# A change to a kernel

A Trainium2 kernel in raw Bass. Each change is traced through the code before it is run; then its result is given, and at the end why.

## The inputs

From the reference program:

~~~python
D_MODEL = 2048
BATCH = 1
SEQ = 256
DEPTH = 1
F32 = jnp.float32
MIX_WIDTH = D_MODEL
N_MIXERS = 4
GROUP_WIDTH = MIX_WIDTH // N_MIXERS
SWA_HEADS = 8
SWA_KV_HEADS = 2
SWA_HEAD_DIM = GROUP_WIDTH // SWA_HEADS
WINDOW = 128
SWA_BLOCK = 128
CONV_CH = GROUP_WIDTH
CONV_WIDTH = 31
MLA_HEADS = 4
MLA_Q_LORA = 512
MLA_KV_LORA = 256
MLA_NOPE = 128
MLA_ROPE = 64
MLA_V = GROUP_WIDTH // MLA_HEADS
MLA_QBLK = 128
ROPE_THETA = 10000.0
SSM_CH = GROUP_WIDTH
SSM_GROUP_IN = 16
SSM_GROUPS = SSM_CH // SSM_GROUP_IN
SSM_STATE = 64
DT_MIN = 0.001
DT_MAX = 0.1
REL_BUCKETS = 32
REL_MAX_DIST = 128
MEM_TOKENS = 256
XA_HEADS = 4
XA_HEAD_DIM = 128
N_EXPERT_GROUPS = 4
EXPERTS_PER_GROUP = 8
N_EXPERTS = N_EXPERT_GROUPS * EXPERTS_PER_GROUP
EXPERT_TOPK = 2
EXPERT_FF = 512
EXPERT_BLOCK = 256
NORM_EPS = 1e-6
NEG_INF = -1e30
IN_WIDTH = sum(IN_SPLITS)
kernel_name = 'hybrid_parallel_heads_hmoe_trunk'
~~~

The reference program's inputs, by name, type and shape:

~~~text
x: float32 [1, 256, 2048]
mem: float32 [1, 256, 2048]
rel_bias: float32 [32, 8]
ln_mix_g: float32 [1, 2048]
w_in: float32 [1, 2048, 3136]
swa_qn_g: float32 [1, 64]
swa_kn_g: float32 [1, 64]
swa_sinks: float32 [1, 8]
conv_dw_w: float32 [1, 31, 512]
conv_dw_b: float32 [1, 512]
conv_ln_g: float32 [1, 512]
conv_ln_b: float32 [1, 512]
conv_pw_w: float32 [1, 512, 512]
conv_pw_b: float32 [1, 512]
mla_qa_g: float32 [1, 512]
mla_kva_g: float32 [1, 256]
mla_wq_b: float32 [1, 512, 768]
mla_wkv_b: float32 [1, 256, 1024]
mla_qn_nope_g: float32 [1, 128]
mla_qn_rope_g: float32 [1, 64]
mla_kn_nope_g: float32 [1, 128]
mla_kn_rope_g: float32 [1, 64]
ssm_a_re: float32 [1, 32, 64]
ssm_a_im: float32 [1, 32, 64]
ssm_log_dt: float32 [1, 32]
ssm_b_re: float32 [1, 32, 64, 16]
ssm_b_im: float32 [1, 32, 64, 16]
ssm_c_re: float32 [1, 32, 16, 64]
ssm_c_im: float32 [1, 32, 16, 64]
ssm_d: float32 [1, 512]
ssm_glu_w: float32 [1, 512, 512]
ssm_glu_b: float32 [1, 512]
mix_out_g: float32 [1, 2048]
w_out: float32 [1, 2048, 2048]
ln_cross_g: float32 [1, 2048]
mem_ln_g: float32 [1, 2048]
xa_wq: float32 [1, 2048, 512]
xa_wk: float32 [1, 2048, 512]
xa_wv: float32 [1, 2048, 512]
xa_qn_g: float32 [1, 128]
xa_kn_g: float32 [1, 128]
xa_wo: float32 [1, 512, 2048]
ln_moe_g: float32 [1, 2048]
moe_w_group: float32 [1, 2048, 4]
moe_b_group: float32 [1, 4]
moe_w_expert: float32 [1, 2048, 32]
moe_b_expert: float32 [1, 32]
moe_w_gate: float32 [1, 32, 2048, 512]
moe_w_up: float32 [1, 32, 2048, 512]
moe_w_down: float32 [1, 32, 512, 2048]
~~~

## The kernel

This version passes the check below. Parts that the changes do not touch are left out, as marked.

~~~python
from contextlib import ExitStack
import numpy as np
import concourse.bass as bass
from concourse import mybir
F32 = mybir.dt.float32
F32R = mybir.dt.float32r
I32 = mybir.dt.int32
U32 = mybir.dt.uint32
ALU = mybir.AluOpType
ACT = mybir.ActivationFunctionType
AX = mybir.AxisListType
P = 128
T = 256
TT = T // P
D = 2048
KD = D // P
# ... lines 17 to 19 left out
NEG = -1e30
SWA_H, SWA_KV, SWA_D = 8, 2, 64
CONV_W = 31
MLA_H, NOPE, ROPE = 4, 128, 64
QK_D = NOPE + ROPE
# ... lines 25 to 31 stand in the diff
SLOTS = 32
COLS = 4
TABLE = 2 * T // SLOTS + 2
MAIN = 2
PIECE = 2048
# ... lines 37 to 44 left out
for _n, _w in (("ident", 128), ("flip", 128), ("ones", 128), ("ltri", 128), ("causal", 256), ("cmask", 128), ("slot", 128),
               ("rev", 32), ("rev_group", 32), ("cos", 64), ("sin", 64), ("eps", 1), ("extra", 1), ("own", 1)):
# ... lines 47 to 51 left out
def constants():
# ... lines 53 to 69 left out
    put("cos", np.cos(ang).reshape(TT, P, 32).transpose(1, 0, 2).reshape(P, 64))
    put("sin", np.sin(ang).reshape(TT, P, 32).transpose(1, 0, 2).reshape(P, 64))
# ... lines 72 to 76 left out
    large = 16 + (np.log(np.maximum(dist, 1).astype(np.float32) / 16) / np.log(128 / 16) * 16).astype(np.int32)
    bucket = np.where(d0 < 16, d0, np.minimum(large, 31))
    oh = np.zeros((N_BUCKET + 1, BIAS_W), np.float32)
    oh[bucket[ok], m[ok]] = 1.0
    oh[N_BUCKET, ~ok] = NEG
# ... lines 82 to 92 stand in the diff
    t += ["cm", "sqT0", "sqT1", "skT", "sl00", "sl01", "gs3", "cv", "sl10", "sl11", "sl12", "sl13"]
    t += ["qnT0", "qnT1", "qrT0", "qrT1", "knT0", "knT1", "krT", "ml0", "ml10", "ml11"]
    t += ["sp00", "sp01", "so0", "pw0", "pw1", "kxT0", "kxT1", "mp0", "mo0", "mp10", "mp11", "mo1"]
    t += ["sp10", "sp11", "sp12", "sp13", "so1", "gs1", "gs2", "gs0"]
# ... lines 97 to 103 left out
TASKS = task_order()
TASK_NO = {name: i for i, name in enumerate(TASKS)}
IN_COLS = {"u": (2624, 512), "za": (768, 512), "zg": (1280, 512), "cq": (1792, 512), "ckv": (2304, 320),
           "sq": (0, 512), "skv": (512, 256)}
WO_ORDER = (3, 1, 2, 0)
def piece_order():
    w = [(g, q) for g in ("u", "za", "zg", "cq", "ckv", "sq", "skv") for q in range(4)]
# ... lines 111 to 118 left out
LAST_USE = {"u": "u1", "za": "za1", "zg": "zg1", "cq": "cq1", "ckv": "ckv1", "sq": "sq1", "skv": "skv1",
            "wqb": "mq11", "wkvb": "mkv11", "xv": "xv1", "glu": "glu1", "xk": "xk1", "pw": "pw1", "wo0": "wo01",
            "wo1": "wo11", "wo2": "wo21", "wo3": "wo31", "xq": "xq1"}
PIECE_NO = {key: i for i, key in enumerate(PIECES)}
# ... lines 123 to 141 left out
SEMS = [
    "psum_filled", "psum_drained", "act_order", "dve_order", "pool_order",
# ... lines 144 to 153 left out
def trunk(nc, inp, const_d, bucket_d, out):
    ctx = ExitStack()
    with ctx:
        def sb(name, shape, dt=F32, stack=ctx):
            return stack.enter_context(nc.sbuf_tensor(name, shape, dt))
# ... lines 159 to 163 left out
        bank = [ctx.enter_context(nc.psum_tensor(f"bank{i}", [P, 512], F32)) for i in range(8)]
# ... lines 165 to 171 left out
        ring = sb("ring", [P, RING * PIECE])
# ... lines 173 to 178 left out
        SM = sb("small", [P, 320])
        GK = sb("gain_cols", [P, 6 + KD])
        BC = sb("row_bcast", [P, 172])
        front = ExitStack()
        HT = sb("hT", [P, KD, T], stack=front)
        OT = sb("oT", [P, KD, T], stack=front)
        XN = sb("xn_tok", [P, D], stack=front)
        GB = sb("gain_rows", [P, D], stack=front)
        UT = sb("uT", [P, GC, T], stack=front)
        ZP = sb("z_padded", [P, GC, T + CONV_W - 1], stack=front)
        CKV = sb("ckv", [P, TT, 320], stack=front)
        KNT = sb("knT", [P, MLA_H, T], stack=front)
        KRT = sb("krT", [P, T], stack=front)
        SQ = sb("sq_tok", [P, TT, GW], stack=front)
# ... lines 193 to 207 stand in the diff
        SL0, SL1, PT0, PT1 = HF[:, 0:1024], HF[:, 1024:3072], HF[:, 3072:4096], L0
        PT = scr[:, 2048:4096]
        BT = scr[:, 4096:6144].rearrange("p (h j) -> p h j", h=SWA_H)
        CQ = scr[:, 6144:7168].rearrange("p (t n) -> p t n", t=TT)
        QRT = scr[:, 6144:7168].rearrange("p (h t) -> p h t", h=MLA_H)
        CQT = scr[:, 7168:8192].rearrange("p (k t) -> p k t", k=4)
# ... lines 214 to 221 stand in the diff
        KD2 = flat(OT[:, 2:4, :]).rearrange("p (t v n) -> p t v n", t=TT, v=SWA_KV)
        ZG = OT[:, 8:12, :]
        BDm = flat(OT[:, 0:4, :]).rearrange("p (c n) -> p c n", c=2)
        CMm = flat(OT[:, 4:8, :]).rearrange("p (c n) -> p c n", c=2)
# ... lines 226 to 235 stand in the diff
        ZT = ZP[:, :, 0:T]
        VX = GB[:, 0:1024].rearrange("p (m n) -> p m n", m=2)
        KX = GB[:, 1024:2048].rearrange("p (m n) -> p m n", m=2)
        KXT = UT
        GB2 = scr[:, 2048:4096]
        QX = scr[:, 4096:5120].rearrange("p (t n) -> p t n", t=TT)
        QXT = scr[:, 5120:6144].rearrange("p (k t) -> p k t", k=4)
        XL = scr[:, 6144:8192].rearrange("p (n h w) -> p n h w", n=TT, h=XA_H)
        XPT = scr[:, 8192:10240].rearrange("p (n i q) -> p n i q", n=TT, i=8)
        XOT = scr[:, 10240:11264].rearrange("p (k t) -> p k t", k=4)
# ... lines 246 to 260 left out
        WR = Y[:, 0, 1024:1024 + KD * 36].rearrange("p (k n) -> p k n", k=KD)
        RB = Y[:, 1, :]
        chosen = RT[:, 0:64].rearrange("p (t e) -> p t e", t=TT)
        RL = RT[:, 128:200].rearrange("p (t n) -> p t n", t=TT)
        tab_at = TASK_NO["tab"] % 8
        others = [bank[(tab_at + 1 + i) % 8] for i in range(7)]
# ... lines 267 to 270 left out
        def wait_task(eng, name):
            eng.wait_ge(s["psum_drained"], TASK_NO[name] + 1)
        def wait_turn(eng, name):
            eng.wait_ge(s["psum_drained"], TASK_NO[name])
        def wait_filled(eng, name):
            eng.wait_ge(s["psum_filled"], TASK_NO[name] + 1)
        class Steps:
            def __init__(self, eng, order):
                self.eng, self.order, self.count = eng, order, {}
            def sent(self, ins, sem=None):
                sem = sem or self.order
                self.count[sem] = self.count.get(sem, 0) + 1
                ins.then_inc(s[sem], 1)
                return sem, self.count[sem]
            def link(self, ins, sem=None):
                sem, n = self.sent(ins, sem)
                self.eng.wait_ge(s[sem], n)
# ... lines 288 to 334 left out
        def _(sp):
            def sp_load(dst, src, sem):
                sp.dma_start(dst, src).then_inc(s[sem], 16)
# ... lines 338 to 343 left out
            for i, key in enumerate(PIECES):
                if i >= FRONT_RING:
                    wait_filled(sp, LAST_USE[PIECES[i - FRONT_RING][0]])
                src, _, _ = piece_source(key)
                sp.dma_start(piece_view(key), src).then_inc(slot_in[i % FRONT_RING], 16)
# ... lines 349 to 362 left out
                if key == ("cq", 0):
                    wait_filled(sp, "ssmC1")
# ... lines 365 to 435 left out
        def _(pool):
            def load(dst, src, sem):
                pool.dma_start(dst, src).then_inc(s[sem], 16)
# ... lines 439 to 453 left out
            load(GK[:, 6:22], inp["ln_moe_g"][0].rearrange("(p k) -> p k", k=KD), "rows_in")
        @block.tensor
        def _(pe):
            task = [0]
            def fill(name, cols=512, parts=P):
                assert TASKS[task[0]] == name, (name, TASKS[task[0]])
                if task[0] >= 8:
                    pe.wait_ge(s["psum_drained"], task[0] - 7)
                task[0] += 1
                return bank[(task[0] - 1) % 8][0:parts, 0:cols]
# ... lines 464 to 468 left out
            def transposes(name, ins, parts=P, cols=P):
                b = fill(name, cols=len(ins) * cols, parts=parts)
                for i, a in enumerate(ins):
                    mm = pe.transpose(b[:, cols * i:cols * i + cols], a, ident[0:a.shape[0], 0:a.shape[0]])
                filled(mm)
            def model_transposes(prefix, tt, src):
                v = src.rearrange("p (f k) -> p k f", k=KD)
                for q in range(4):
                    transposes(f"{prefix}{tt}{q}", [v[:, 4 * q + i, :] for i in range(4)])
            def token_major(name, pieces, lhs, tt, n, cols, at=0):
                b = fill(name, cols=cols)
                chunks = [(key, c) for key in pieces for c in range(piece_source(key)[1])]
                for i, (key, c) in enumerate(chunks):
                    if c == 0:
                        arrived(key)
                    mm = pe.matmul(b, lhs(i)[:, P * tt:P * tt + P], piece_view(key)[:, c, at:at + cols],
# ... lines 485 to 494 stand in the diff
                            arrived(key)
                        mm = pe.matmul(b[:, T * f:T * f + T], piece_view(key)[:, c, a:a + P], rhs(i),
                                       start=i == 0, stop=i == n - 1)
                filled(mm)
            def hT(i):
                return HT[:, i, :]
            def b_products(js):
                for j in js:
                    q, jj = j % 4, j // 4
                    b = fill(f"bu{j}")
                    for c in range(2):
                        mm = pe.matmul(b[:, T * c:T * c + T], BL[32 * q:32 * q + 32, c, jj, :],
                                       UT[32 * q:32 * q + 32, jj, :], start=True, stop=True)
                    filled(mm)
# ... lines 509 to 518 stand in the diff
            for tt in range(TT):
                pe.wait_ge(s["xn"], tt + 1)
                model_transposes("xT", tt, xn_of[tt])
# ... lines 522 to 530 stand in the diff
            filled(pe.transpose(b[:, TAPS:TAPS + NROW], VR[0:NROW, P:2 * P], ident[0:NROW, 0:NROW]))
            pe.wait_ge(s["bias_in"], 32)
            pe.wait_ge(s["zeroed"], 1)
# ... lines 534 to 563 stand in the diff
                model_transposes("mT", tt, xn_of[tt])
            wait_task(pe, "mT13")
            for g in ("xv", "xk"):
                for tt in range(TT):
                    token_major(f"{g}{tt}", [(g, q) for q in range(4)], hT, tt, KD, 512)
            pe.wait_ge(s["gelu"], 1)
            for i in range(2):
                feature_major(f"glu{i}", [("glu", 0)], lambda k: OT[:, 12 + k, :], 2 * i, GC)
            pe.wait_ge(s["cq_n"], 1)
            for tt in range(TT):
                v = CQ[:, tt, :].rearrange("p (f k) -> p k f", k=4)
# ... lines 575 to 579 left out
            for tt in range(TT):
                for g in range(2):
                    b = fill(f"mq{tt}{g}", cols=384)
# ... lines 583 to 588 left out
            for tt in range(TT):
                for g in range(2):
                    b = fill(f"mkv{tt}{g}")
# ... lines 592 to 757 left out
            def route_quarter(n, c):
                wait_task(pe, f"hT{n}{c}")
                if c == 0:
                    pe.wait_ge(s["router_w"], 1)
                    pe.wait_ge(s["psum_drained"], TASK_NO[f"rl{n}"] - 7)
# ... lines 763 to 771 left out
            pe.wait_ge(s["psum_drained"], TASK_NO["xq1"] - 7)
# ... lines 773 to 831 left out
            def gate_up(f, b, i, at, arrived_at, slots):
# ... lines 833 to 837 left out
                pieces = [moe_slot(slot) for slot in slots]
# ... lines 839 to 956 left out
        def _(act):
            st = Steps(act, "act_order")
            task = [0]
            act.dma_start(K[:, :], const_d).then_inc(s["const_in"], 16)
            def drain(name, dst, view=None, cols=512, parts=P, func=ACT.Copy, scale=1.0, bias=None):
                assert TASKS[task[0]] == name, (name, TASKS[task[0]])
                act.wait_ge(s["psum_filled"], task[0] + 1)
                src = bank[task[0] % 8][0:parts, 0:cols]
                src = src if view is None else view(src)
                task[0] += 1
                if bias is None:
                    ins = nc.scalar.activation(dst, src, func, scale=scale)
                else:
                    ins = nc.scalar.activation(dst, src, func, bias=bias, scale=scale)
                ins.then_inc(s["psum_drained"], 1)
            def drain_parts(name, parts):
# ... lines 973 to 976 left out
                for i, (dst, src, kw) in enumerate(parts):
# ... lines 978 to 980 left out
                    else:
                        ins.then_inc(s["psum_drained"], 1)
            def four(n):
                return lambda b: b.rearrange("p (k t) -> p k t", k=n)
            def mean_square(src, junk, at, sem):
                st.link(nc.scalar.activation(junk, src, ACT.Square, scale=float(D) ** -0.5,
                                             accum_out=SM[:, at:at + 1]), sem)
            def memory_square(i):
                for h in range(2):
                    st.link(nc.scalar.activation(flat(KNT[:, :, :]), xn_of[i][:, 1024 * h:1024 * h + 1024], ACT.Square,
                                                 scale=float(D) ** -0.5,
                                                 accum_out=SM[:, 272 + 2 * i + h:273 + 2 * i + h]),
                            "mem_sq" if h else None)
            def drain_model(prefix, tt):
                for q in range(4):
                    drain(f"{prefix}{tt}{q}", HT[:, 4 * q:4 * q + 4, P * tt:P * tt + P], four(4))
            def exps(scores, n, w, base, sem):
                for i in range(n):
                    ins = nc.scalar.activation(scores[:, w * i:w * i + w], scores[:, w * i:w * i + w], ACT.Exp,
                                               bias=SM[:, 224 + base + i:225 + base + i],
                                               accum_out=SM[:, 240 + base + i:241 + base + i])
                    st.link(ins, sem if i == n - 1 else None)
# ... lines 1003 to 1008 left out
            act.wait_ge(s["ssm_in"], 16 * 7)
            st.link(nc.scalar.activation(SM[0:SSM_TILES, 2:4], SM[0:SSM_TILES, 0:2], ACT.Exp), "step_size")
            act.wait_ge(s["lam_in"], 1)
            st.link(nc.scalar.activation(SR[:, 4, :], SR[:, 2, :], ACT.Exp))
# ... lines 1013 to 1034 stand in the diff
            for i in range(2):
# ... lines 1036 to 1045 stand in the diff
            for tt in range(TT):
                drain(f"sq{tt}", SQ[:, tt, :])
            act.wait_ge(s["dist_out"], 16)
            for tt in range(TT):
                drain(f"skv{tt}", SKV[:, tt, :], cols=256)
            drain("y1", OT[:, 14:16, :], four(2))
# ... lines 1052 to 1054 left out
            st.link(nc.scalar.activation(L0[:, 0:1024], L0[:, 0:1024], ACT.Tanh, scale=0.7978845608028654), "gelu_th")
            for g, dst in (("xv", VX), ("xk", KX)):
                for tt in range(TT):
                    drain(f"{g}{tt}", dst[:, tt, :])
            for i in range(2):
                drain_parts(f"glu{i}", [(UT[:, 2 * i + f, :], lambda b, f=f: b[:, T * f:T * f + T],
                                         dict(func=ACT.Tanh, scale=0.5, bias=SM[:, 153 + 2 * i + f:154 + 2 * i + f]))
                                        for f in range(2)])
            act.wait_ge(s["rows_in"], 16 * 8)
            for tt in range(TT):
                drain_parts(f"cqT{tt}", [(CQT[:, k, P * tt:P * tt + P], lambda b, k=k: b[:, P * k:P * k + P],
                                          dict(func=ACT.Copy, scale=GK[:, k:k + 1])) for k in range(4)])
            drain_parts("ckvT", [(CKVT[:, k, :], lambda b, k=k: b[:, T * k:T * k + T],
                                  dict(func=ACT.Copy, scale=GK[:, 4 + k:5 + k])) for k in range(2)])
            for tt in range(TT):
                for g in range(2):
                    drain(f"mq{tt}{g}", MQ[:, tt, 384 * g:384 * g + 384], cols=384)
# ... lines 1072 to 1074 left out
            def root_mean_square(name, dst):
                drain(name, dst, cols=T, func=ACT.Sqrt, scale=1.0 / GW, bias=const("eps"))
            drain("cm", RG[:, 0, :], cols=T, scale=1.0 / GW)
            for tt in range(TT):
                drain(f"sqT{tt}", SQT[:, :, P * tt:P * tt + P], four(4), scale=SM[:, 152:153])
            drain("skT", SKT[:, :, :].rearrange("p v (t q) -> p t v q", t=TT),
# ... lines 1081 to 1090 left out
            for tt in range(TT):
                drain(f"qnT{tt}", QNT[:, :, P * tt:P * tt + P], four(4), scale=col("mla_qn_nope_g"))
            for tt in range(TT):
                drain(f"qrT{tt}", QRT[0:64, :, P * tt:P * tt + P], four(4), parts=64)
            for tt in range(TT):
                drain(f"knT{tt}", KNT[:, :, P * tt:P * tt + P], four(4), scale=col("mla_kn_nope_g"))
            drain("krT", KRT[0:64, :], cols=T, parts=64)
            mla_scale = float(QK_D) ** -0.5
            for i, name in enumerate(("ml0", "ml10", "ml11")):
                drain(name, L0[:, 512 * i:512 * i + 512], scale=mla_scale)
            drain("sp00", PT0[:, 0:512])
            drain("sp01", PT0[:, 512:1024])
            drain("so0", OT[:, 0:4, 0:P], four(4))
# ... lines 1104 to 1116 left out
            for m in range(2):
                drain(f"kxT{m}", KXT[:, :, P * m:P * m + P], four(4), scale=col("xa_kn_g"))
            drain("mp0", PT[:, 0:512])
            drain("mo0", OT[:, 8:12, 0:P], four(4))
            drain("mp10", PT[:, 512:1024])
            drain("mp11", PT[:, 1024:1536])
            drain("mo1", OT[:, 8:12, P:T], four(4))
            for i in range(4):
                drain(f"sp1{i}", PT1[:, 512 * i:512 * i + 512])
            drain("so1", OT[:, 0:4, P:T], four(4))
# ... lines 1127 to 1138 left out
            def drain_query(n):
                wait_turn(act, f"qxT{n}")
                drain(f"qxT{n}", QXT[:, :, P * n:P * n + P], four(4), scale=col("xa_qn_g"))
            def drain_scores(n):
                wait_turn(act, f"xl{n}0")
                for i in range(2):
                    drain(f"xl{n}{i}", XL[:, n, 2 * i:2 * i + 2, :], four(2), scale=float(P) ** -0.5)
# ... lines 1146 to 1148 left out
            def drain_values(n):
                wait_turn(act, f"xp{n}0")
                for i in range(2):
                    drain(f"xp{n}{i}", XPT[:, n, 4 * i:4 * i + 4, :], four(4))
                drain(f"xo{n}", XOT[:, :, P * n:P * n + P], four(4))
            def drain_turned(n, c):
                wait_turn(act, f"hT{n}{c}")
                drain(f"hT{n}{c}", HT[:, 4 * c:4 * c + 4, P * n:P * n + P], four(4))
            def quarter_square(n, c):
                wait_task(act, f"co{c}{n}")
                st.link(nc.scalar.activation(XGS[:, :], X[:, n, 512 * c:512 * c + 512], ACT.Square,
                                             scale=float(D) ** -0.5,
# ... lines 1161 to 1165 left out
            def group_exps(tt):
                act.wait_ge(s["g_parts"], tt + 1)
                part = RB[:, 8 * tt:8 * tt + 8]
                nc.scalar.activation(part[:, 0:4], part[:, 0:4], ACT.Exp, accum_out=part[:, 6:7]).then_inc(s["g_exp"], 1)
                nc.scalar.activation(part[:, 4:5], part[:, 4:5], ACT.Exp).then_inc(s["g_exp"], 1)
# ... lines 1171 to 1190 left out
            drain("rl0", RL[:, 0, :], cols=36)
# ... lines 1192 to 1207 left out
            drain("cnt", RT[:, 320:352], cols=32)
# ... lines 1209 to 1212 left out
            def block_middle(f, b):
                act.wait_ge(f["at_filled"], tally(b, 1, 1))
                act.wait_ge(f["mixed"], tally(b, 2, 0))
                nc.scalar.activation(flat(SWT[:, :, :]), turn_bank[:, 256:512], ACT.Copy).then_inc(f["at_out"], 1)
# ... lines 1217 to 1219 left out
                nc.scalar.activation(TH[:, :, :], gate_t, ACT.Tanh, scale=0.5).then_inc(f["gate_th"], 1)
# ... lines 1221 to 1224 left out
            drain("tab", RT[:, 480:480 + 2 * TABLE], cols=2 * TABLE)
# ... lines 1226 to 1249 left out
        def _(dve):
            st = Steps(dve, "dve_order")
            link = st.link
            v = nc.vector
            def bc(ap, shape):
                return ap.to_broadcast(shape)
            def rsqrt(r):
                a, y, w = (SM[:, o:o + r] for o in (160, 176, 192))
# ... lines 1258 to 1264 left out
            def root_column(at):
                a, y, w = SM[:, 160:161], SM[:, 176:177], SM[:, 192:193]
                link(v.tensor_scalar(a, SM[:, at:at + 1], EPS, None, ALU.add))
# ... lines 1268 to 1273 left out
            def model_norm(dst, src, gain, at, sem):
                y, scale = root_column(at)
                link(v.tensor_scalar(y, y, scale, None, ALU.mult))
                link(v.scalar_tensor_tensor(dst, src, y, gain, ALU.mult, ALU.mult), sem)
            def head_norm(src, tmp, r, d, sem=None):
                t = tmp[:, 0:r * d].rearrange("p (r d) -> p r d", r=r)
                link(v.tensor_tensor(t, src, src, ALU.mult))
                link(v.tensor_reduce(SM[:, 160:160 + r], t, AX.X, ALU.add))
                link(v.tensor_scalar(SM[:, 160:160 + r], SM[:, 160:160 + r], 1.0 / d, EPS, ALU.mult, ALU.add))
# ... lines 1283 to 1292 stand in the diff
            for tt in range(TT):
                dve.wait_ge(s["mean_sq"], tt + 1)
                model_norm(xn_of[tt], X[:, tt, :], GB[:, :], 144 + tt, "xn")
            dve.wait_ge(s["ssm_in"], 16 * 7)
            dve.wait_ge(s["step_size"], 1)
            dt = bc(SM[0:SSM_TILES, 2:4].unsqueeze(2), [SSM_TILES, 2, 64])
            def row(r):
                return SR[:, r, :]
            def grouped(r):
                return SR[:, r, :].rearrange("p (g n) -> p g n", g=2)
# ... lines 1303 to 1305 left out
            link(v.tensor_scalar(row(5), row(3), 1.0 / (2.0 * np.pi), magic, ALU.mult, ALU.add))
            link(v.tensor_scalar(row(5), row(5), magic, None, ALU.subtract))
            link(v.scalar_tensor_tensor(row(3), row(5), -6.28125, row(3), ALU.mult, ALU.add))
            link(v.scalar_tensor_tensor(row(3), row(5), -(2.0 * np.pi - 6.28125), row(3), ALU.mult, ALU.add))
            link(v.tensor_scalar(row(3), row(3), 3.1415925, -3.1415925, ALU.min, ALU.max), "lam_in")
# ... lines 1311 to 1333 stand in the diff
                shape = [P, 4, 2, 64]
                out4 = CMm[:, c, :].rearrange("p (j g n) -> p j g n", j=4, g=2)
                link(v.tensor_tensor(out4, bc(c_raw[:, c, 0:256].rearrange("p (j n) -> p j n", j=4).unsqueeze(2), shape),
                                     bc(const("cmask").rearrange("p (g n) -> p g n", g=2).unsqueeze(1), shape),
# ... lines 1338 to 1344 stand in the diff
                                             b_raw[:, 1, 0:256].rearrange("p (j i) -> p j i", i=16)),
                            (bc(fac_r.unsqueeze(2), bs), bc(fac_i.unsqueeze(2), bs)), bt[2], bs)
            for c in range(2):
                for g in range(2):
# ... lines 1349 to 1391 stand in the diff
                link(v.tensor_tensor(SM[:, 146 + i:147 + i], SM[:, 272 + 2 * i:273 + 2 * i],
                                     SM[:, 273 + 2 * i:274 + 2 * i], ALU.add))
                model_norm(xn_of[i], xn_of[i], GB[:, :], 146 + i, "mem_n")
# ... lines 1395 to 1401 stand in the diff
            wait_task(dve, "ckv1")
            head_norm(CKV[:, :, 0:256], APT, TT, 256, "ckv_n")
            def rope(x, heads, TMP):
                sh = [P, TT, heads, 32]
                cos, sin = (bc(const(n).rearrange("p (t f) -> p t f", t=TT).unsqueeze(2), sh) for n in ("cos", "sin"))
# ... lines 1407 to 1409 left out
                link(v.tensor_tensor(a, x1, cos, ALU.mult))
                link(v.tensor_tensor(b, x2, sin, ALU.mult))
                link(v.tensor_tensor(c, x1, sin, ALU.mult))
                link(v.tensor_tensor(d, x2, cos, ALU.mult))
                link(v.tensor_tensor(x1, a, b, ALU.subtract))
# ... lines 1415 to 1417 left out
            head_norm(kr, APT, TT, 64)
            link(v.tensor_tensor(kr, kr, bc(BC[:, 72:136].unsqueeze(1), [P, TT, 64]), ALU.mult))
            link(rope(kr.unsqueeze(2), 1, APT))
            wait_task(dve, "sq1")
            link(v.tensor_scalar(SM[:, 152:153], col("swa_qn_g"), float(SWA_D) ** -0.5, None, ALU.mult))
            link(v.tensor_scalar(SM[:, 153:157], PR[:, TAPS + ROW["ssm_glu_b"]:TAPS + ROW["ssm_glu_b"] + 4], 0.5, None,
                                 ALU.mult))
            head_norm(flat(SQ[:, :, :]).rearrange("p (r n) -> p r n", n=SWA_D), APT, TT * SWA_H, SWA_D, "sq_n")
            wait_task(dve, "y1")
# ... lines 1427 to 1449 left out
            za = ZP[:, :, CONV_W - 1:]
# ... lines 1451 to 1453 left out
            for w in range(CONV_W):
                for c in range(GC):
# ... lines 1456 to 1458 left out
                    else:
                        dve.wait_ge(s["conv_part"], GC * (w - 1) + c + 1)
                        ins = v.scalar_tensor_tensor(acc[:, c, :], z, tap, acc[:, c, :], ALU.mult, ALU.add)
# ... lines 1462 to 1491 left out
            def row_maximum(scores, n, w, base, sem, sink=None):
# ... lines 1493 to 1497 left out
                link(v.tensor_scalar(neg, m, -1.0, None, ALU.mult), sem)
            def normalise(scores, n, w, base, sem):
# ... lines 1500 to 1502 left out
                link(v.tensor_tensor(p3, p3, bc(sums.unsqueeze(2), [P, n, w]), ALU.mult), sem)
# ... lines 1504 to 1554 left out
            def add_residual(name, tt, n):
# ... lines 1556 to 1558 left out
                v.tensor_tensor(x, x, bank[TASK_NO[name] % 8][:, :], ALU.add).then_inc(s["psum_drained"], 1)
# ... lines 1560 to 1592 left out
            def first_best(x, n):
                top, at, t = take(1), take(1), take(n)
# ... lines 1595 to 1598 left out
            def choose(tt):
# ... lines 1600 to 1605 left out
                for k, x in enumerate((in_g, rest)):
                    top, at = first_best(x, N_EXP)
# ... lines 1608 to 1613 left out
            def group_parts(tt, g_top, tops):
                part = RB[:, 8 * tt:8 * tt + 8]
                link(v.tensor_scalar(part[:, 0:4], RL[:, tt, 0:4], g_top, None, ALU.subtract))
                link(v.tensor_tensor(part[:, 4:5], tops[1], tops[0], ALU.subtract), "g_parts")
            def place_tokens(tt):
                wait_turn(dve, f"pos{tt}")
                wait_filled(dve, f"pos{tt}")
                v.scalar_tensor_tensor(posm[:, tt, :], bank[TASK_NO[f"pos{tt}"] % 8][:, 0:32], 1.0, chosen[:, tt, :],
                                       ALU.add, ALU.mult).then_inc(s["psum_drained"], 1)
                wait_task(dve, f"pos{tt}")
            def token_weights(tt, marks):
                dve.wait_ge(s["g_exp"], 2 * tt + 2)
                part = RB[:, 8 * tt:8 * tt + 8]
# ... lines 1627 to 1646 left out
            for tt in range(TT):
# ... lines 1648 to 1662 left out
                y, scale = root_column(150 + tt)
# ... lines 1664 to 1669 left out
                ins = v.scalar_tensor_tensor(RL[:, tt, :], logits, RS[:, tt:tt + 1], BC[:, 136:172], ALU.mult, ALU.add)
                if tt == 0:
                    link(ins)
                else:
                    ins.then_inc(s["psum_drained"], 1)
# ... lines 1675 to 1684 left out
            def drain_cols(f, b, at):
# ... lines 1686 to 1719 left out
            def add(f, b, tt, first=False):
                dve.wait_ge(f["mixed"], tally(b, 2, tt + 1))
                for c in range(COLS):
                    y = Y[:, tt, 512 * c:512 * c + 512]
                    x = X[:, tt, 512 * c:512 * c + 512] if first else y
                    ins = v.tensor_tensor(y, x, mix[c][:, :], ALU.add)
# ... lines 1726 to 1730 left out
            with dve.Fori(1, n_reg) as i:
                e = dve.value_load(blk_e[0:1, bass.ds(i - 1, 1)], min_val=0, max_val=N_EXP - 1)
                at = off[:, bass.ds(i - 1, 1)]
                dve.wait_ge(head["x_rows"], tally(i, 1, 0))
                dve.wait_ge(head["at_filled"], tally(i, 1, 0))
                for tt in range(TT):
                    v.tensor_scalar(PD[:, tt:tt + 1], posm[:, tt, bass.ds(e, 1)], at, None,
                                    ALU.subtract).then_inc(s["over_part"], 1)
# ... lines 1739 to 1780 left out
def kernel(**inputs):
# ... lines 1782 to 1790 left out
    for name, a in zip(("const", "bucket"), constants()):
        arrays[f"in_{name}_dram"] = a
        fixed.append(nc.dram_tensor(f"in_{name}_dram", a.shape, F32, kind="ExternalInput").ap())
# ... lines 1794 to 1797 left out
~~~

## The check

Each version is built for the chip and then run in the instruction-level simulator with its race detector on. The run must end, and the outputs must be finite and agree with the reference within bounds. A version can fail by a data race, a semaphore race, a deadlock, NaN or inf, wrong values, a read of memory that it has not written, or a refusal by the build. The simulator fills memory that was never written with NaN and refuses most reads of bytes that still belong to an earlier tile.

## Change 1, to the kernel above

~~~diff
--- before.py
+++ after.py
@@ -25,7 +25,8 @@
 XA_H = 4
 SSM_TILES = 16
 HALF = SSM_TILES // 2
-SCAN_L = 16
+CHUNK = 64
+CHUNKS = T // CHUNK
 N_GROUPS, PER_GROUP = 4, 8
 N_EXP = N_GROUPS * PER_GROUP
 FF = 512
@@ -82,11 +83,11 @@
     return c, oh
 def task_order():
     t = [f"xT{tt}{q}" for tt in range(TT) for q in range(4)]
-    t += ["u0", "u1", "ssmP", "params", "bias", "za0", "ssmB0", "ssmB1", "ssmC0", "ssmC1"]
+    t += ["u0", "ssmP", "u1", "ssmB0", "ssmB1", "ssmC0", "ssmC1", "params", "bias"]
     t += [f"bu{j}" for j in range(HALF)]
-    t += ["za1", "zg0", "zg1", "cq0", "y0"]
+    t += ["za0", "za1", "zg0", "zg1", "y0"]
     t += [f"bu{j}" for j in range(HALF, SSM_TILES)]
-    t += ["cq1", "ckv0", "ckv1", "sq0", "sq1", "skv0", "skv1", "y1"]
+    t += ["cq0", "cq1", "ckv0", "ckv1", "sq0", "sq1", "skv0", "skv1", "y1"]
     t += [f"mT{tt}{q}" for tt in range(TT) for q in range(4)]
     t += ["xv0", "xv1", "xk0", "xk1", "glu0", "glu1"]
     t += ["cqT0", "cqT1", "ckvT", "mq00", "mq01", "mq10", "mq11", "mkv00", "mkv01", "mkv10", "mkv11"]
@@ -193,15 +194,15 @@
         SKV = sb("skv_tok", [P, TT, 256], stack=front)
         SQT = sb("sqT", [P, GC, T], stack=front)
         SKT = sb("skT", [P, SWA_KV, T], stack=front)
-        PW = sb("lam_powers", [P, 2, SSM_TILES, SCAN_L], stack=front)
+        RG = sb("conv_rows", [P, 2, T], stack=front)
         BL = sb("ssm_b_lhs", [P, 2, 4, P], stack=front)
         CL = sb("ssm_c_lhs", [P, 2, 4, P], stack=front)
         front.close()
         def flat(ap):
             return ap.rearrange("p a b -> p (a b)")
         scr = ring[:, FRONT_RING * PIECE:RING * PIECE]
-        XS = scr[:, 0:4096].rearrange("p (c j k l) -> p c j k l", c=2, j=HALF, k=SCAN_L)
-        XSt = scr[:, 0:4096].rearrange("p (c j t) -> p c j t", c=2, j=HALF)
+        XS = scr[:, 0:4096].rearrange("p (n c j k) -> p c j n k", c=2, j=HALF, k=CHUNK)
+        XSn = scr[:, 0:4096].rearrange("p (n w) -> p n w", n=CHUNKS)
         APT = scr[:, 4096:6144]
         L0 = scr[:, 0:2048]
         HF = flat(HT[:, :, :])
@@ -214,8 +215,10 @@
         QNT = CQT
         MQ = scr[:, 8192:9728].rearrange("p (t n) -> p t n", t=TT)
         MKV = scr[:, 9728:11776].rearrange("p (t n) -> p t n", t=TT)
-        T1 = scr[:, 11776:12032].rearrange("p (c j k) -> p c j k", c=2, j=HALF)
-        T2 = scr[:, 12032:12288].rearrange("p (c j k) -> p c j k", c=2, j=HALF)
+        UNIT = scr[:, 8192:10240].rearrange("p (c j k) -> p c j k", c=2, j=SSM_TILES)
+        DECAY = scr[:, 10240:12288].rearrange("p (h c j k) -> p h c j k", h=2, c=2, j=HALF)
+        T1 = SM[:, 288:304].rearrange("p (c j) -> p c j", c=2)
+        T2 = SM[:, 304:320].rearrange("p (c j) -> p c j", c=2)
         XNO = flat(OT[:, 0:8, :])
         xn_of = [XN[:, :], XNO]
         CKVT = OT[:, 0:2, :]
@@ -226,10 +229,10 @@
         b_raw = flat(OT[:, 12:14, :]).rearrange("p (c n) -> p c n", c=2)
         c_raw = flat(OT[:, 14:16, :]).rearrange("p (c n) -> p c n", c=2)
         SR = flat(SQT[:, :, :]).rearrange("p (r n) -> p r n", r=8)[0:SSM_TILES]
+        SR2 = flat(SKT[:, :, :]).rearrange("p (r n) -> p r n", r=4)[0:SSM_TILES]
         VR = flat(SQ[:, :, :])
         DSB = flat(SKV[:, :, :])[0:SWA_H, 0:BIAS_W]
         SQG = CL[:, :, :, :].rearrange("p a b c -> p (a b c)").rearrange("p (k t) -> p k t", k=GC)
-        RG = PW[:, :, :, :].rearrange("p a b c -> p (a b c)").rearrange("p (r t) -> p r t", r=2)
         SQ2 = KNT
         SQ0 = XN[:, 1024:2048].rearrange("p (k t) -> p k t", k=GC)
         RG2 = BL[:, :, :, :].rearrange("p a b c -> p (a b c)").rearrange("p (r t) -> p r t", r=4)
@@ -485,10 +488,17 @@
                                    start=i == 0, stop=i == n - 1)
                 filled(mm)
                 return mm
-            def feature_major(name, pieces, rhs, first, n):
-                b = fill(name)
+            def feature_major(name, pieces, rhs, first, n, between=None):
+                if between is None:
+                    b = fill(name)
+                else:
+                    pe.wait_ge(s["psum_drained"], TASK_NO[name] - 7)
+                    b = bank[TASK_NO[name] % 8][:, 0:512]
                 chunks = [(key, c) for key in pieces for c in range(4)]
                 for f in range(2):
+                    if f and between is not None:
+                        between()
+                        fill(name)
                     a = P * (first + f)
                     for i, (key, c) in enumerate(chunks):
                         if c == 0:
@@ -509,10 +519,11 @@
             def c_products(half):
                 b = fill(f"y{half}")
                 for f in range(2):
+                    pe.wait_ge(s["scan_done"], 4 * half + 2 * f + 2)
                     for q in range(4):
                         for c in range(2):
                             mm = pe.matmul(b[32 * q:32 * q + 32, T * f:T * f + T],
-                                           CL[:, c, 2 * half + f, 32 * q:32 * q + 32], XSt[:, c, 4 * f + q, :],
+                                           CL[:, c, 2 * half + f, 32 * q:32 * q + 32], XS[:, c, 4 * f + q],
                                            start=c == 0, stop=c == 1)
                 filled(mm)
             pe.wait_ge(s["const_in"], 16)
@@ -522,9 +533,16 @@
             wait_task(pe, "xT13")
             u = [("u", q) for q in range(4)]
             feature_major("u0", u, hT, 0, KD)
-            feature_major("u1", u, hT, 2, KD)
-            pe.wait_ge(s["ssm_lam"], 1)
-            transposes("ssmP", [SR[:, r, :] for r in (5, 6, 2, 7)], cols=SSM_TILES)
+            def state_rows():
+                pe.wait_ge(s["ssm_lam"], 2)
+                transposes("ssmP", [SR[:, r, :] for r in (4, 5, 6, 2, 7)], cols=SSM_TILES)
+            feature_major("u1", u, hT, 2, KD, between=state_rows)
+            for c in range(2):
+                pe.wait_ge(s["ssm_b"], 1)
+                transposes(f"ssmB{c}", [BDm[:, c, P * i:P * i + P] for i in range(4)])
+            for c in range(2):
+                pe.wait_ge(s["ssm_c"], 1)
+                transposes(f"ssmC{c}", [CMm[:, c, P * i:P * i + P] for i in range(4)])
             pe.wait_ge(s["params_in"], 16 * 17)
             b = fill("params", cols=TAPS + NROW)
             pe.transpose(b[:, 0:TAPS], VR[0:TAPS, 0:P], ident[0:TAPS, 0:TAPS])
@@ -534,30 +552,21 @@
             filled(pe.matmul(fill("bias", cols=BIAS_W, parts=SWA_H), VR[0:N_BUCKET + 1, 256:264],
                              VR[0:N_BUCKET + 1, 264:264 + BIAS_W], start=True, stop=True))
             za, zg = [("za", q) for q in range(4)], [("zg", q) for q in range(4)]
-            feature_major("za0", za, hT, 0, KD)
-            for c in range(2):
-                pe.wait_ge(s["ssm_b"], 1)
-                transposes(f"ssmB{c}", [BDm[:, c, P * i:P * i + P] for i in range(4)])
-            for c in range(2):
-                pe.wait_ge(s["ssm_c"], 1)
-                transposes(f"ssmC{c}", [CMm[:, c, P * i:P * i + P] for i in range(4)])
             wait_task(pe, "ssmC1")
             b_products(range(HALF))
+            feature_major("za0", za, hT, 0, KD)
             feature_major("za1", za, hT, 2, KD)
             feature_major("zg0", zg, hT, 0, KD)
             feature_major("zg1", zg, hT, 2, KD)
             def projection(g, cols, tts=range(TT)):
                 for tt in tts:
                     token_major(f"{g}{tt}", [(g, q) for q in range(4)], hT, tt, KD, cols)
-            projection("cq", 512, (0,))
-            pe.wait_ge(s["scan_done"], 1)
             c_products(0)
             b_products(range(HALF, SSM_TILES))
-            projection("cq", 512, (1,))
+            projection("cq", 512)
             projection("ckv", 320)
             projection("sq", 512)
             projection("skv", 256)
-            pe.wait_ge(s["scan_done"], 2)
             c_products(1)
             for tt in range(TT):
                 pe.wait_ge(s["mem_n"], tt + 1)
@@ -1013,22 +1022,22 @@
             st.link(nc.scalar.activation(SR[:, 6, :], SR[:, 3, :], ACT.Sin))
             st.link(nc.scalar.activation(SR[:, 7, :], SR[:, 3, :], ACT.Sin, scale=0.5), "lam_out")
             drain("u0", UT[:, 0:2, :], four(2))
+            drain("ssmP", SM[:, 16:96], cols=80)
             drain("u1", UT[:, 2:4, :], four(2))
-            drain("ssmP", SM[:, 16:80], cols=64)
+            for c in range(2):
+                drain(f"ssmB{c}", BL[:, c, :, :], four(4))
+            for c in range(2):
+                drain(f"ssmC{c}", CL[:, c, :, :], four(4), scale=1.0 if c == 0 else -1.0)
             drain("params", PR[:, :], cols=TAPS + NROW)
             drain("bias", DSB, cols=BIAS_W, parts=SWA_H)
+            def drain_states(js):
+                for j in js:
+                    drain(f"bu{j}", XS[:, :, j % HALF], lambda b: b.rearrange("p (c n k) -> p c n k", c=2, k=CHUNK))
+            drain_states(range(HALF))
             act.wait_ge(s["psum_drained"], TASK_NO["bias"] + 1)
             act.dma_start(dist_d, DSB).then_inc(s["dist_out"], 16)
             act.wait_ge(s["zeroed"], 1)
             drain("za0", ZP[:, 0:2, CONV_W - 1:CONV_W - 1 + T], four(2))
-            for c in range(2):
-                drain(f"ssmB{c}", BL[:, c, :, :], four(4))
-            for c in range(2):
-                drain(f"ssmC{c}", CL[:, c, :, :], four(4), scale=1.0 if c == 0 else -1.0)
-            def drain_states(js):
-                for j in js:
-                    drain(f"bu{j}", XSt[:, :, j % HALF, :], four(2))
-            drain_states(range(HALF))
             act.wait_ge(s["mem_in"], 16)
             memory_square(0)
             drain("za1", ZP[:, 2:4, CONV_W - 1:CONV_W - 1 + T], four(2))
@@ -1036,10 +1045,10 @@
                 drain(f"zg{i}", ZG[:, 2 * i:2 * i + 2, :], four(2), func=ACT.Tanh, scale=0.5)
             act.wait_ge(s["mem1_in"], 16)
             memory_square(1)
-            drain("cq0", CQ[:, 0, :])
             drain("y0", OT[:, 12:14, :], four(2))
             drain_states(range(HALF, SSM_TILES))
-            drain("cq1", CQ[:, 1, :])
+            for tt in range(TT):
+                drain(f"cq{tt}", CQ[:, tt, :])
             for tt in range(TT):
                 drain(f"ckv{tt}", CKV[:, tt, :], cols=320)
             act.wait_ge(s["psum_drained"], TASK_NO["bias"] + 1)
@@ -1283,10 +1292,10 @@
                 rsqrt(r)
                 link(v.tensor_tensor(src, src, bc(SM[:, 176:176 + r].unsqueeze(2), [P, r, d]), ALU.mult), sem)
             def complex_product(dst, a, b, tmp, shape):
-                link(v.tensor_tensor(tmp, a[1], b[1], ALU.mult))
+                st.sent(v.tensor_tensor(tmp, a[1], b[1], ALU.mult))
                 link(v.tensor_tensor(dst[0], a[0], b[0], ALU.mult))
                 link(v.tensor_tensor(dst[0], dst[0], tmp, ALU.subtract))
-                link(v.tensor_tensor(tmp, a[1], b[0], ALU.mult))
+                st.sent(v.tensor_tensor(tmp, a[1], b[0], ALU.mult))
                 link(v.tensor_tensor(dst[1], a[0], b[1], ALU.mult))
                 link(v.tensor_tensor(dst[1], dst[1], tmp, ALU.add))
             dve.wait_ge(s["gain_in"], 16)
@@ -1311,23 +1320,24 @@
             link(v.memset(VR[N_BUCKET:N_BUCKET + 1, 256:264], 1.0), "zeroed")
             link(v.memset(ZP[:, :, 0:CONV_W - 1], 0.0), "zeroed")
             dve.wait_ge(s["lam_out"], 1)
+            lam_r, lam_i, norm, low = (SR2[:, r, :] for r in range(4))
             link(v.tensor_tensor(row(7), row(7), row(7), ALU.mult))
-            link(v.tensor_scalar(row(7), row(7), -2.0, 1.0, ALU.mult, ALU.add))
-            link(v.tensor_tensor(row(5), row(4), row(7), ALU.mult))
-            link(v.tensor_tensor(row(6), row(4), row(6), ALU.mult))
-            link(v.tensor_tensor(row(4), row(0), row(0), ALU.mult))
+            link(v.tensor_scalar(row(5), row(7), -2.0, 1.0, ALU.mult, ALU.add))
+            st.sent(v.tensor_tensor(lam_r, row(4), row(5), ALU.mult))
+            st.sent(v.tensor_tensor(lam_i, row(4), row(6), ALU.mult))
+            st.sent(v.tensor_tensor(norm, row(0), row(0), ALU.mult))
             link(v.tensor_tensor(row(7), row(1), row(1), ALU.mult))
-            link(v.tensor_tensor(row(4), row(4), row(7), ALU.add))
-            link(v.reciprocal(row(4), row(4)))
-            link(v.tensor_scalar(row(3), row(5), 1.0, None, ALU.subtract))
-            link(v.tensor_tensor(row(2), row(3), row(0), ALU.mult))
-            link(v.tensor_tensor(row(7), row(6), row(1), ALU.mult))
-            link(v.tensor_tensor(row(2), row(2), row(7), ALU.add))
-            link(v.tensor_tensor(row(2), row(2), row(4), ALU.mult))
-            link(v.tensor_tensor(row(7), row(6), row(0), ALU.mult))
-            link(v.tensor_tensor(row(3), row(3), row(1), ALU.mult))
-            link(v.tensor_tensor(row(7), row(7), row(3), ALU.subtract))
-            link(v.tensor_tensor(row(7), row(7), row(4), ALU.mult), "ssm_lam")
+            link(v.tensor_tensor(norm, norm, row(7), ALU.add))
+            st.sent(v.reciprocal(norm, norm))
+            link(v.tensor_scalar(low, lam_r, 1.0, None, ALU.subtract))
+            st.sent(v.tensor_tensor(row(2), low, row(0), ALU.mult))
+            st.sent(v.tensor_tensor(row(7), lam_i, row(1), ALU.mult))
+            st.sent(v.tensor_tensor(row(3), lam_i, row(0), ALU.mult))
+            link(v.tensor_tensor(low, low, row(1), ALU.mult))
+            st.sent(v.tensor_tensor(row(2), row(2), row(7), ALU.add))
+            link(v.tensor_tensor(row(3), row(3), low, ALU.subtract))
+            st.sent(v.tensor_tensor(row(2), row(2), norm, ALU.mult), "ssm_lam")
+            link(v.tensor_tensor(row(7), row(3), norm, ALU.mult), "ssm_lam")
             wait_filled(dve, "xT13")
             dve.wait_ge(s["const_in"], 16)
             for c in range(2):
@@ -1338,7 +1348,7 @@
                                      ALU.mult), "ssm_c" if c else None)
             link(v.memset(BDm, 0.0))
             wait_task(dve, "ssmP")
-            lam_r, lam_i, fac_r, fac_i = (SM[:, 16 + 16 * i:32 + 16 * i] for i in range(4))
+            mag, cos1, sin1, fac_r, fac_i = (SM[:, 16 + 16 * i:32 + 16 * i] for i in range(5))
             bs = [P, SSM_TILES, 16]
             bt = [APT[:, 256 * i:256 * i + 256].rearrange("p (j i) -> p j i", i=16) for i in range(3)]
             complex_product((bt[0], bt[1]), (b_raw[:, 0, 0:256].rearrange("p (j i) -> p j i", i=16),
@@ -1349,43 +1359,51 @@
                     o = BDm[64 * g:64 * g + 64, c, :].rearrange("p (j i) -> p j i", i=32)
                     link(v.tensor_copy(o[:, :, 16 * g:16 * g + 16], bt[c][64 * g:64 * g + 64]),
                          "ssm_b" if c and g else None)
-            for c, lam in enumerate((lam_r, lam_i)):
-                link(v.tensor_copy(PW[:, c, :, 0:1], lam.unsqueeze(2)))
-            for n in (1, 2, 4, 8):
+            for c, part in enumerate((cos1, sin1)):
+                link(v.tensor_copy(UNIT[:, c, :, 0:1], part.unsqueeze(2)))
+            for n in (1, 2, 4, 8, 16, 32):
                 sh = [P, SSM_TILES, n]
                 t = APT[:, 0:SSM_TILES * n].rearrange("p (j n) -> p j n", n=n)
-                complex_product((PW[:, 0, :, n:2 * n], PW[:, 1, :, n:2 * n]), (PW[:, 0, :, 0:n], PW[:, 1, :, 0:n]),
-                                (bc(PW[:, 0, :, n - 1:n], sh), bc(PW[:, 1, :, n - 1:n], sh)), t, sh)
-            signed = []
-            for at, power in ((80, 0), (112, SCAN_L - 1)):
-                a = SM[:, at:at + 32].rearrange("p (c j) -> p c j", c=2)
-                link(v.tensor_copy(a[:, 0, :].unsqueeze(2), PW[:, 1, :, power:power + 1]))
-                link(v.tensor_scalar(a[:, 1, :], a[:, 0, :], -1.0, None, ALU.mult))
-                signed.append(a)
+                complex_product((UNIT[:, 0, :, n:2 * n], UNIT[:, 1, :, n:2 * n]), (UNIT[:, 0, :, 0:n], UNIT[:, 1, :, 0:n]),
+                                (bc(UNIT[:, 0, :, n - 1:n], sh), bc(UNIT[:, 1, :, n - 1:n], sh)), t, sh)
+            for half in range(2):
+                r = mag[:, HALF * half:HALF * half + HALF].unsqueeze(2)
+                for c in range(2):
+                    link(v.tensor_copy(DECAY[:, half, c], bc(r, [P, HALF, CHUNK])))
+                link(v.memset(DECAY[:, half, :, :, 0], 0.0))
+            carry_r = SM[:, 96:112]
+            carry_i = SM[:, 112:144].rearrange("p (c j) -> p c j", c=2)
+            st.sent(v.tensor_tensor(carry_r, mag, UNIT[:, 0, :, CHUNK - 1], ALU.mult))
+            link(v.tensor_tensor(carry_i[:, 0, :], mag, UNIT[:, 1, :, CHUNK - 1], ALU.mult))
+            link(v.tensor_scalar(carry_i[:, 1, :], carry_i[:, 0, :], -1.0, None, ALU.mult))
+            def turn_states(half, g, out, back, sem=None):
+                sh = [P, 4, CHUNKS, CHUNK]
+                tiles = slice(HALF * half + 4 * g, HALF * half + 4 * g + 4)
+                cos, sin = (bc(UNIT[:, c, tiles, :].unsqueeze(2), sh) for c in range(2))
+                re, im = (XS[:, c, 4 * g:4 * g + 4] for c in range(2))
+                a, b = (APT[:, 1024 * i:1024 * i + 1024].rearrange("p (j n k) -> p j n k", j=4, n=CHUNKS) for i in range(2))
+                st.sent(v.tensor_tensor(a, re, sin, ALU.mult))
+                link(v.tensor_tensor(b, im, sin, ALU.mult))
+                st.sent(v.tensor_tensor(re, re, cos, ALU.mult))
+                link(v.tensor_tensor(im, im, cos, ALU.mult))
+                st.sent(v.tensor_tensor(re, re, b, out), sem)
+                link(v.tensor_tensor(im, im, a, back), sem)
             def scan_half(half):
                 tiles = slice(HALF * half, HALF * half + HALF)
-                def step(dst, src, power, sign, t1, t2, shape):
-                    re = bc(PW[:, 0, tiles, power].unsqueeze(1).unsqueeze(3), shape)
-                    im = bc(sign[:, :, tiles].unsqueeze(3), shape)
-                    link(v.tensor_tensor(t1, src, re, ALU.mult))
-                    link(v.tensor_tensor(t2, src, im, ALU.mult))
-                    link(v.tensor_tensor(dst, dst, t1, ALU.add))
-                    link(v.tensor_tensor(dst, dst, t2[:, ::-1], ALU.add))
-                for i in range(1, SCAN_L):
-                    step(XS[:, :, :, :, i], XS[:, :, :, :, i - 1], 0, signed[0], T1, T2, [P, 2, HALF, SCAN_L])
-                for k in range(1, SCAN_L):
-                    step(XS[:, :, :, k, SCAN_L - 1:], XS[:, :, :, k - 1, SCAN_L - 1:], SCAN_L - 1, signed[1],
-                         T1[:, :, :, 0:1], T2[:, :, :, 0:1], [P, 2, HALF, 1])
-                n = SCAN_L - 1
-                sh = [P, HALF, n, n]
-                t = APT[:, 0:HALF * n * n].rearrange("p (j k l) -> p j k l", j=HALF, k=n)
-                for dst, src, power, op in ((0, 0, 0, ALU.add), (0, 1, 1, ALU.subtract), (1, 1, 0, ALU.add),
-                                            (1, 0, 1, ALU.add)):
-                    link(v.tensor_tensor(t, bc(PW[:, power, tiles, 0:n].unsqueeze(2), sh),
-                                         bc(XS[:, src, :, 0:n, n:], sh), ALU.mult))
-                    o = XS[:, dst, :, 1:, 0:n]
-                    link(v.tensor_tensor(o, o, t, op), "scan_done" if (dst, src) == (1, 0) else None)
-            wait_task(dve, f"bu{HALF - 1}")
+                for g in range(2):
+                    wait_task(dve, f"bu{HALF * half + 4 * g + 3}")
+                    turn_states(half, g, ALU.add, ALU.subtract)
+                decay = DECAY[:, half].rearrange("p c j k -> p (c j k)")
+                for n in range(CHUNKS):
+                    if n:
+                        ends, first = XS[:, :, :, n - 1, CHUNK - 1], XS[:, :, :, n, 0]
+                        st.sent(v.tensor_tensor(T1, ends, bc(carry_r[:, tiles].unsqueeze(1), [P, 2, HALF]), ALU.mult))
+                        link(v.tensor_tensor(T2, ends, carry_i[:, :, tiles], ALU.mult))
+                        link(v.tensor_tensor(first, first, T1, ALU.add))
+                        link(v.tensor_tensor(first, first, T2[:, ::-1], ALU.add))
+                    link(v.tensor_tensor_scan(XSn[:, n, :], decay, XSn[:, n, :], 0.0, ALU.mult, ALU.add))
+                for g in range(2):
+                    turn_states(half, g, ALU.subtract, ALU.add, "scan_done")
             scan_half(0)
             def memory_norm(i):
                 dve.wait_ge(s["mem_sq"], i + 1)
@@ -1395,7 +1413,6 @@
             dve.wait_ge(s["mem_gain_in"], 16)
             memory_norm(0)
             memory_norm(1)
-            wait_task(dve, f"bu{SSM_TILES - 1}")
             scan_half(1)
             wait_task(dve, "cq1")
             head_norm(CQ, APT, TT, 512, "cq_n")
~~~

### Trace

1. Inventory, in diff order.
 - Constants: `CHUNK` 64, `CHUNKS` 4.
 - Task order: ssmP between u0 and u1; ssmB/C, params, bias, bu0-7 before za0; cq0 after bu15.
 - Buffers: `RG` is its own tensor in place of PW; `XS` regrouped as (n c j k); `UNIT`, `DECAY` in `scr`; `T1`, `T2` in SM; `SR2` over SKT.
 - PE: `between` in `feature_major`, five-row ssmP, `scan_done` waits inside `c_products`.
 - ACT: drains reordered, bu drain view changed.
 - DVE: `st.sent` without a wait, new lambda rows, chunked scan, scan_done counted in twos.

2. Task numbers. xT fills 0-7, u0 is 8, ssmP 9, u1 10, ssmB0-C1 11-14, params 15, bias 16, bu0-7 17-24, za0 25, za1 26, zg0/1 27/28, y0 29, bu8-15 30-37, cq0 38. PE emits u0, ssmP (inside u1), u1, B, C, params, bias, bu, za, zg, y0, bu, cq, ckv, sq, skv, y1. ACT drains in that same order. The `assert` in `fill` and `drain` agrees at each name.

3. Does u1 write its bank before it is free? `pe.wait_ge(s["psum_drained"], TASK_NO[name] - 7)` waits for 3, and bank 10 % 8 = 2 was task 2's. Then `between()` fills task 9, bank 1, and `fill(name)` takes task 10. ACT empties bank 1 while PE writes the second half of bank 2. The second half's start clears flags in bank 2 but no data, and the first half is already summed. No conflict.

4. Deadlock around ssmP? PE waits for `ssm_lam` 2. DVE gets there after `lam_out`, which ACT raises before its u0 drain, so neither needs ssmP. DVE then raises `ssm_c`, waits for ssmP drained, and raises `ssm_b`. PE wants ssm_b and ssm_c at 1 each, after u1. The chain runs forward. params needs loads whose issuing lines are left out.

5. Lambda rows, unwaited. `sent` of lam_r, lam_i, norm, then `link(row(7))`: the link waits for the total dve_order count, so all four have completed. The reciprocal is covered by the next link. The last pair counts `ssm_lam` 1 and 2, and both PE and the link wait for 2.
 One write-after-read remains: `row(2), low, row(0)` is sent, and two instructions later `link(v.tensor_tensor(low, low, row(1)...` writes `low`. Can that write overtake the read? The Trainium skill's VectorE page states the queue is strict FIFO and that the next op does not start until the pipe empties; its measured danger is read-after-write. The earlier read is likely consumed before then, so this write likely does not pass it.
 Arithmetic: row2 = ((lam_r-1)·row0 + lam_i·row1)/norm and row7 = (lam_i·row0 - (lam_r-1)·row1)/norm, as in the old code. ssmP carries rows 4,5,6,2,7 = mag, cos, sin, fac_r, fac_i into SM 16:96, matching the five names.

6. Space. XS occupies scr 0:4096, APT 4096:6144, CQ 6144:7168, UNIT 8192:10240 (2·16·64), DECAY 10240:12288 (2·2·8·64). The end equals the old T2's end. MQ and MKV reuse the last two, but mq is filled after y1, whose PE wait is scan_done 8, so DVE has finished with them. RG's 512 columns equal PW's. SR2 is 4 rows of 128 in SKT, drained much later. T1/T2 take SM 288:320, while mem squares end at 276; SM users in left-out lines are unseen.

7. UNIT. Copies put e^{iθ} at k=0; n = 1..32 doubles it, so UNIT[k] = e^{iθ(k+1)} through k=63. The temporary is at most 16·32 = 512 columns of APT. In `complex_product` each unwaited tmp is followed by a link before the subtraction or addition reads it.

8. Scan values. `turn_states(..., ADD, SUB)` gives re·cos + im·sin and im·cos - re·sin, i.e. times the conjugate. Before re and im are overwritten, `link(b)` has waited for a as well. The scan is y = mag·y + v, with `DECAY[..., 0]` zero restarting each of the 16 (c,j) runs in 1024 elements. Chunk 0 starts at 0.
 For n=1, the carry must be mag·UNIT[63]·y_63, because UNIT[0] conjugate cancels one θ. `carry_r` and `carry_i` are just that. T2 = (re·im_c, -im·im_c), reversed, adds -im·im_c to re and re·im_c to im: correct. n=3 repeats this with chunk 2's end. Turning back uses SUB, ADD: correct.

9. Ordering of XS. DVE waits for bu3 then bu7 (bu11, bu15 in half 1). While it turns tiles 0:4, ACT writes tiles 4:8, which are disjoint 64-wide runs. The back turns raise scan_done to 2, 4, 6, 8; PE waits `4 * half + 2 * f + 2` = 2, 4, 6, 8. The f=0 products read tiles 0:4 while g=1 changes 4:8. No value can be met by only one of a pair. bu8 overwrites XS only after ACT has drained y0, so PE's reads are over.

10. Shapes. ACT's bu drain is [P,2,4,64] both sides; PSUM column c·256+n·64+k is token order. The turn operands have three free dims, like the old `[P, HALF, n, n]` products. `tensor_tensor_scan` takes plain 1024-wide SBUF rows from partition 0. The matmul moving operand `XS[:, c, 4 * f + q]` is [P,4,64] into a [32,256] output: 256 elements in the right order. Would the builder demand equal ranks? No printed line decides that; the pattern itself is legal for the engine.

11. Moved and removed waits. The `cq1` wait still precedes `head_norm(CQ...)`. b_products waits for ssmC1 drained, 15, which includes u1's UT. `za0` still waits for `zeroed`, and DSB's DMA for bias drained. mem_sq 2 comes after zg1, ahead of y0, so memory_norm and scan_half(1) can proceed. SP's `wait_filled(sp, "ssmC1")` is met earlier, and the OT areas of BDm and CMm are read by then.

12. Weighing. No fault follows from the printed lines. The riskiest new access is PE reading XS tiles 0:4 while DVE turns 4:8, closed by `pe.wait_ge(s["scan_done"], 4 * half + 2 * f + 2)`. Residual doubts are the three-dimensional moving operand and the unwaited write of `low`. The version is expected to pass.

Verdict before the run: it passes the check (chance of passing: 77 in 100).

### Result

The version passed the check.

## Why change 1 passed

A near version failed with a data race:

~~~text
RaceCondition: Single-core race (core 0)
READ(ring) without proper synchronization with prior op WRITE(ring) which is DVE instruction #153, but this READ is only synchronized with DVE instructions through #142.
Prior Instruction I-8012 : DVE TensorTensor wait:S[dve_order]>=139 out=[dt.float32@ring_set+12288:[[24576, 128], [64, 4], [1024, 4], [1, 64]]] in=[dt.float32@ring_set+12288:[[24576, 128], [64, 4], [1024, 4], [1, 64]], dt.float32@ring_set+17408:[[24576, 128], [1, 1024]]] op=AluOpType.add  update:S[dve_order]++1
[cut]
~~~

From that version to this one:

~~~diff
--- before.py
+++ after.py
@@ -1406,6 +1406,4 @@
                     turn_states(half, g, ALU.subtract, ALU.add, "scan_done")
             scan_half(0)
-            wait_task(dve, f"bu{HALF - 1}")
-            scan_half(0)
             def memory_norm(i):
                 dve.wait_ge(s["mem_sq"], i + 1)
~~~

`scan_half(0)` works on `XS` in place. The PE may read tiles 0:4 only after their last DVE write, and the place where this could most easily break is `pe.wait_ge(s["scan_done"], 4 * half + 2 * f + 2)`. Each half raises `scan_done` four times, so its waits are 2, 4, 6 and 8. These mean "finished" only if each half is scanned once. The rule comes from the code and the message: no DVE write to the tiles may follow the increment that frees them until the PE has read them.

The near version ran `scan_half(0)` again, behind `wait_task(dve, f"bu{HALF - 1}")`, which was already met. The blamed write adds into a [4, 4, 64] block from the operand 5120 elements after it, which is `b` in `APT`. That is `re` of the forward turn of tiles 0:4. From the second `scan_done` increment, the first call's back turn of tiles 4:8 takes 6 instructions, and the second call's write is the 5th of its turn. 142 + 6 + 5 = 153 matches the message, so the write is the second call's. The reader is cut; likely it is the PE's first `y0` product, which had waited only for `scan_done` 2.

In this version the next writer of those tiles is the drain of `bu8`, which ACT runs after draining `y0`.

The trace in hindsight. Step 9 decided it: counts 2, 4, 6, 8 against the PE waits, and `bu8` after `y0`. Step 5 has false words. "two instructions later" should be three: `row(7)` and `row(3)` are sent between the read of `low` and its write. "VectorE page states the queue is strict FIFO" is misattributed: the PSUM and TensorE pages state it. "does not start until the pipe empties" drops that page's warning that a next op which is not held starts earlier. The pass settles the unwaited `low` write and the [4, 64] moving operand for the build and the simulator only; neither was run on a chip. Left-out lines: the `params` loads in step 4, SM users in step 6, SP's loads after `ssmC1` in step 11.

To carry over. When an in-place pass signals readers by a running count, check that the pass runs exactly once per counted group and that no write to those bytes comes between the increment the reader waits for and the end of its read.
